# A change to a kernel

A Trainium2 kernel in raw Bass. Each change is traced through the code before it is run; then its result is given, and at the end why.

## The inputs

From the reference program:

~~~python
D_MODEL = 1024
BATCH = 1
SEQ = 256
DEPTH = 4
N_MIXERS = 3
N_GDN = (DEPTH + 2) // 3
N_SB = (DEPTH + 1) // 3
N_DSA = DEPTH // 3
D_FF = 2816
NORM_EPS = 1e-6
ROPE_THETA = 500000.0
Q_BLOCK = 128
GDN_HEADS = 8
GDN_HEAD_DIM = 128
GDN_DIM = GDN_HEADS * GDN_HEAD_DIM
GDN_CONV = 4
GDN_CHUNK = 64
GDN_IN = 4 * GDN_DIM + 2 * GDN_HEADS
SB_HEADS = 8
SB_HEAD_DIM = 128
SB_DIM = SB_HEADS * SB_HEAD_DIM
DSA_HEADS = 8
DSA_Q_RANK = 384
DSA_KV_RANK = 256
DSA_ROPE_DIM = 32
DSA_NOPE_DIM = 96
DSA_QK_DIM = DSA_ROPE_DIM + DSA_NOPE_DIM
DSA_V_DIM = 128
DSA_IDX_HEADS = 8
DSA_IDX_DIM = 64
DSA_TOPK_MAX = 256
DSA_IN = DSA_Q_RANK + DSA_KV_RANK + DSA_ROPE_DIM + DSA_IDX_DIM + DSA_IDX_HEADS
DEPTH_2 = 2
GRID_W = 64
CTX_LEN = 256
N_SUB = 3
NA_HEADS = 8
NA_HEAD_DIM = 64
NA_KH = 8
NA_KW = 16
ML_HEADS = 4
ML_HEAD_DIM = 128
ML_CHUNK = 128
ROPE_THETA_2 = 10000.0
SG_CHUNK = 128
SG_WIDTH = 2048
SG_GROUPS = 8
NA_WIDTH = NA_HEADS * NA_HEAD_DIM
ML_WIDTH = ML_HEADS * ML_HEAD_DIM
def setup_inputs(seed=0):
    out = dict(first_inputs(seed))
    for name, value in second_inputs(seed + 1).items():
        if name != "x":
            out[name + "_2"] = value
    return out
def setup_inputs(seed=0):
    import zlib
    import numpy as np
    out = dict(_drawn_inputs(seed))
    spreads = {}
    factors = {'dsa_cq_norm': 3.309,
     'dsa_ckv_norm': 8.0,
     'dsa_kidx_norm': 3.391,
     'na_rpb_2': 47.613,
     'ml_head_g_2': 8.0,
     'sg_ln_g_2': 8.0,
     'sg_ln_b_2': 40.959,
     'sg_b_s_2': 3.888}
    for name, (base, spread) in spreads.items():
        noise = np.random.default_rng([zlib.crc32(name.encode()), seed]).standard_normal(out[name].shape)
        drawn = base * np.exp(spread * noise) if base else spread * noise
        out[name] = jnp.asarray(drawn.astype(out[name].dtype))
    for name, factor in factors.items():
        out[name] = (out[name] * factor).astype(out[name].dtype)
    return out
~~~

## The kernel

This version passes the check below. Parts that the changes do not touch are left out, as marked.

~~~python
import math
import concourse.bass as bass
from concourse import mybir
from contextlib import ExitStack
FP32 = mybir.dt.float32
FP32R = mybir.dt.float32r
ALU = mybir.AluOpType
ACT = mybir.ActivationFunctionType
AX = mybir.AxisListType
P = 128
D = 1024
KD = D // P
# ... lines 13 to 16 left out
CH = 256
# ... lines 18 to 34 left out
def places():
    out, loads, mixer_loads, norms, ffns, updates = [], 0, 0, 0, 0, 0
    for kind, n in PLAN:
        layer = sum(k in ("gdn", "sb", "dsa") for k, _ in PLAN[:len(out)])
        out.append(dict(kind=kind, n=n, load=loads, mixer_load=mixer_loads, norm=norms, layer=layer, ffn=ffns,
                        update=updates))
# ... lines 41 to 56 left out
C_IDENT = 0
# ... lines 58 to 111 left out
def build(nc, A, out):
# ... lines 113 to 117 left out
    with ExitStack() as shared:
        hT = shared.enter_context(nc.sbuf_tensor("hT", [P, KD, T], FP32))
# ... lines 120 to 136 left out
    pieces.at = PARTS - 2 * GU_SLOTS * GU - 2 * UPB * D - 2 * UPB * T - KD * T
# ... lines 138 to 156 left out
    ps = ctx.enter_context(nc.psum_tensor("ps", [P, 8, PB], FP32))
    ident = consts[:, C_IDENT:C_IDENT + P]
# ... lines 159 to 165 left out
    load_used = sem("load_used")
# ... lines 167 to 187 left out
    dve_step = sem("dve_step")
# ... lines 189 to 200 left out
    def wait_slot_free(sp, load):
        before = load - RING
        if before < 0:
            return
        at = [at for at in PLACES if at["load"] <= before and LOADS[at["kind"]]][-1]
# ... lines 206 to 217 left out
        else:
            before -= OWN_SIGNAL.get(at["kind"], 0)
            sp.wait_ge(load_used, at["mixer_load"] + before - at["load"] + 1)
# ... lines 221 to 224 left out
    QUARTERS = [(t, h, slice(h * PB, (h + 1) * PB)) for t in range(TT) for h in range(2)]
# ... lines 226 to 243 left out
    def square_act(act, at, q, k=0, src=x_sb):
        n = at["norm"] + k
        t, h, cols = QUARTERS[q]
        if src is not x_sb:
# ... lines 248 to 250 left out
            else:
                act.wait_ge(ctx_ready, q + 1)
                if at["update"]:
                    act.wait_ge(x_ready, NQ * at["update"])
        elif at["update"]:
            act.wait_ge(x_ready, NQ * (at["update"] - 1) + q + 1)
# ... lines 257 to 262 left out
    def norm_act(act, at, k=0, src=x_sb):
# ... lines 264 to 268 left out
    def norm_pool(pool, at, k=0):
# ... lines 270 to 275 left out
    def scale_dve(q, src, row=False):
        t, h, cols = QUARTERS[q]
# ... lines 278 to 287 left out
    def scale_rows(dve, at, t, src=x_sb):
# ... lines 289 to 305 left out
    def norm_dve(dve, at, after, src=x_sb):
# ... lines 307 to 320 left out
    def modulated(q, c, scale, shift, dst):
        t, h, _ = QUARTERS[q]
# ... lines 323 to 325 left out
    def modulate_dve(dve, at, q, scale, shift, k=0, dst=None):
# ... lines 327 to 338 left out
    def quarter_modulate_act(act, at, q, scale, shift, dst=None):
# ... lines 340 to 344 left out
    def quarter_copy(eng, at, q):
        t, h, _ = QUARTERS[q]
# ... lines 347 to 350 left out
        else:
            nc.scalar.activation(dst, turned_ps(q), ACT.Copy).then_inc(h_shifted, 1)
# ... lines 353 to 360 left out
    def norm_pe(pe, at, t, k=0):
# ... lines 362 to 429 left out
    def ffn_load(sp, at, first, it=None):
# ... lines 431 to 479 left out
    def gu_upper_act(act, at, j, it=None):
# ... lines 481 to 485 left out
        nc.scalar.activation(blocks(gu_hi[:, f % GU_SLOTS, :]), gu_raw(g, j), ACT.Copy).then_inc(gu_upper, 1)
    def down_upper_act(act, at, j, it=None):
# ... lines 488 to 490 left out
        nc.scalar.activation(down_hi[:, f % UPB, :], down_raw(g, j), ACT.Copy).then_inc(down_upper, 1)
    def gu_lower_dve(dve, at, j, it=None):
        g, f = at["load"] + j // 2, NFT * at["ffn"] + j
        dve.wait_ge(gu_upper, count(f + 1, it, 2 * RING))
        nc.vector.tensor_tensor(blocks(gu_lo[:, f % GU_SLOTS, :]), gu_raw(g, j), blocks(gu_hi[:, f % GU_SLOTS, :]),
                                ALU.subtract).then_inc(gu_lower, 1)
    def down_lower_dve(dve, at, j, it=None):
# ... lines 498 to 501 left out
    def table(name):
        nc.scalar.preload_act_table_set(name)
    def split_first_act(act, at):
# ... lines 505 to 507 left out
        if last in MIXERS:
# ... lines 509 to 512 left out
            else:
                act.wait_ge(load_used, at["mixer_load"])
# ... lines 515 to 521 left out
    def ffn_pe(pe, at):
        f0 = NFT * at["ffn"]
        step = 2 * RING
# ... lines 525 to 552 left out
        def quarter(i, q, first, last):
            t, h, cols = QUARTERS[q]
# ... lines 555 to 558 left out
            nc.tensor.matmul(dst, a_u, w_u[:, cols], start=first, stop=False, skip_group_check=True)
            nc.tensor.matmul(dst, a_u, w_l[:, cols], start=False, stop=False, skip_group_check=True)
            return nc.tensor.matmul(dst, a_l, w_u[:, cols], start=False, stop=last, skip_group_check=True)
        norm_pe(pe, at, 0)
        mod_rest_pe(pe, at)
        if at["n"] == CTX_FFN:
            pe.wait_ge(mod_ready, 1)
            pe.wait_ge(x_ready, NQ * (at["update"] - 1) + 2)
# ... lines 567 to 570 left out
        if last_step(at) in MIXERS:
            if at["n"] >= 8:
                pe.wait_ge(x_ready, NQ * (at["update"] - 1) + 3)
            spin(14, 2)
        elif at["n"] < 8 and at["update"]:
            spin(4)
        elif at["n"] == 11:
            pe.wait_ge(x_ready, NQ * (at["update"] - 1) + 3)
# ... lines 579 to 583 left out
        elif at["n"] < 8:
            spin(2)
        elif at["n"] == CTX_FFN:
            pe.wait_ge(x_ready, NQ * (at["update"] - 1) + 3)
            spin(20, 2)
        elif at["n"] == CTX_FFN + 1:
# ... lines 590 to 597 left out
        for i in range(2, tiles0):
# ... lines 599 to 601 left out
            if i == 2 and at["n"] >= 8:
                gate_wait_pe(pe, at)
                if at["n"] in (CTX_FFN, CTX_FFN + 1):
                    pe.wait_ge(*((x_ready, NQ * at["update"]) if at["n"] == CTX_FFN else (ctx_ready, NQ)))
# ... lines 606 to 634 left out
    def ffn_act(act, at):
        if at is PLACES[0]:
            table("silu_and_others")
# ... lines 638 to 646 left out
        for q, (t, h, _) in enumerate(QUARTERS):
            if at["n"] < 8:
                act.wait_ge(turned, NQ * at["norm"] + q + 1)
            elif h == 0:
# ... lines 651 to 654 left out
            nc.scalar.activation(h_hi[:, 4 * h:4 * h + 4, t * P:(t + 1) * P], turned_ps(q), ACT.Copy)\
# ... lines 656 to 673 left out
    def ffn_tiles(eng, at, tile, gu_split, down_split, more=None):
# ... lines 675 to 697 left out
    def ffn_modulation(at):
        layer, j, cond, _ = GATES["ffn", at["n"]]
        return amp[:, 3 * layer + j + 6 * cond, :], mod_cols(layer, 3 * j, cond)
    def ffn_dve(dve, at):
        n, f0 = at["n"], NFT * at["ffn"]
        if not (last_step(at) in MIXERS or at is PLACES[0]):
            split_first_dve(dve, at)
        def lower_rows(t):
            if n >= 8:
                modulate_dve(dve, at, 2 * t, *ffn_modulation(at))
            for q in (2 * t, 2 * t + 1):
                h = q % 2
                dve.wait_ge(h_upper, NQ * at["ffn"] + q + 1)
                part_ = (slice(None), slice(4 * h, 4 * h + 4), slice(t * P, (t + 1) * P))
                nc.vector.tensor_tensor(h_lo[part_], turned_ps(q), h_hi[part_], ALU.subtract).then_inc(h_split, 1)
# ... lines 713 to 718 left out
        def tile(i, it):
# ... lines 720 to 727 left out
            nc.vector.tensor_tensor(a_lo[:, i % UPB, :], a, a_hi[:, i % UPB, :], ALU.subtract).then_inc(act_done, 1)
# ... lines 729 to 734 left out
        elif n == CTX_FFN:
# ... lines 736 to 744 left out
    def add_to_x(dve, at, done, dst, factor, row=None, signal=None):
        for q, (t, h, cols) in enumerate(QUARTERS):
            dve.wait_ge(*done[q])
            src = ps[:, q, :]
            if row is not None:
                gated = xn[:, t, cols] if signal is None else silu[:, 0:2, :].rearrange("p a b -> p (a b)")
                if signal is not None and q:
                    dve.wait_ge(signal, q)
                dve_steps.done(dve, nc.vector.tensor_tensor(gated, src, row[:, cols], ALU.mult))
                src = gated
            nc.vector.scalar_tensor_tensor(out=dst[:, t, cols], in0=src, scalar=factor, in1=dst[:, t, cols],
                                           op0=ALU.mult, op1=ALU.add).then_inc(signal or x_ready, 1)
            scale_next(dve, at, q)
    GH = 8
# ... lines 759 to 776 left out
    MIX_IN = {"gdn": 4, "sb": GH, "dsa": GH, "even": 4, "sgu": 0}
    def mix_in_before(at):
        return sum(MIX_IN[a["kind"]] for a in MIXERS[:MIXERS.index(at)])
    def w_out_sp(sp, at, first, w, tiles=KD, per_load=4):
        w_v = w.rearrange("(k p) d -> p k d", p=P)
        for n in range(tiles // per_load):
            g = at["load"] + first + n
            wait_slot_free(sp, g)
            for m, (a, b) in enumerate(((0, 1), (1, 2), (2, per_load))):
                sp.dma_start(slot(g)[:, a * D:b * D].rearrange("p (k d) -> p k d", d=D),
                             w_v[:, per_load * n + a:per_load * n + b, :]).then_inc(load_done[g % RING], 16)
    def w_out_pe(pe, at, first, lhs, tiles=KD, per_load=4):
        if lhs is hT:
            pe.wait_ge(mix_in_ready, mix_in_before(at) + MIX_IN[at["kind"]])
        def matmul(k, q):
            t, h, _ = QUARTERS[q]
            g = at["load"] + first + k // per_load
            col = (k % per_load) * D + h * PB
            return nc.tensor.matmul(ps[:, q, :], lhs[:, k, t * P:(t + 1) * P], slot(g)[:, col:col + PB],
                                    start=(k == 0), stop=(k == tiles - 1), skip_group_check=True)
        for k in range(tiles - per_load):
# ... lines 798 to 801 left out
            if k % per_load == per_load - 1:
                ins.then_inc(load_used, 1)
        wait_loaded(pe, at["load"] + first + tiles // per_load - 1)
        for q in range(NQ):
            for k in range(tiles - per_load, tiles):
                ins = matmul(k, q)
            ins.then_inc(mix_out_done if q < NQ - 1 else load_used, 1)
    def w_out_done(dve, at):
        split_first_dve(dve, next_step(at))
        end = (load_used, at["mixer_load"] + LOADS[at["kind"]] - OWN_SIGNAL.get(at["kind"], 0))
        before = (NQ - 1) * MIXERS.index(at)
        return [(mix_out_done, before + q + 1) for q in range(NQ - 1)] + [end]
    def bc_last(ap, n):
        return ap[:, :, None].to_broadcast([P, ap.shape[1], n])
    def bc_mid(ap, n):
        return ap[:, None, :].to_broadcast([P, n, ap.shape[1]])
    def col(name, n=P):
        return consts[:, name:name + n]
    NQKV, LEVELS = 24, 7
    HG = 2
    GW = 4 * P
    car = Carve()
    g_tok = car.take(TT, 3 * D)
    g_T = car.take(16, T)
    g_z = car.take(TT, D)
    g_W, g_C0 = (car.take(HG, GW) for _ in range(2))
    g_V, g_QK = (car.take(TT * HG, GW) for _ in range(2))
    g_S = car.take(GH, P)
    gate_row = sb("gate_row", [P, D])
    g_C = [g_C0[:, 0, :], g_C0[:, 1, :], gate_row[:, 0:GW], gate_row[:, GW:2 * GW]]
    g_L = hT[:, :, :].rearrange("p k t -> p (k t)").rearrange("p (g c) -> p g c", c=GW)
    g_Ti = xn[:, :, :].rearrange("p t d -> p (t d)").rearrange("p (g c) -> p g c", c=GW)
    g_sq = g_T[:, 0:8, :].rearrange("p c t -> p (c t)")
    g_osq = g_W[:, :, :].rearrange("p g c -> p (g c)")
# ... lines 836 to 838 left out
    g_beta = g_small[:, 32:48]
# ... lines 840 to 858 left out
    gdn_z = sem("gdn_z")
# ... lines 860 to 865 left out
    gdn_T = sem("gdn_T")
    gdn_kd = sem("gdn_kd")
    gdn_prep = sem("gdn_prep")
    gdn_D = sem("gdn_D")
    gdn_E = sem("gdn_E")
    gdn_L = sem("gdn_L")
    gdn_C = sem("gdn_C")
    gdn_Wps = sem("gdn_Wps")
    gdn_W = sem("gdn_W")
    gdn_TV = sem("gdn_TV")
    gdn_V = sem("gdn_V")
    gdn_ks = sem("gdn_ks")
    gdn_r = sem("gdn_r")
    gdn_ups = sem("gdn_ups")
    gdn_u = sem("gdn_u")
    gdn_Sps = sem("gdn_Sps")
    gdn_S = sem("gdn_S")
    gdn_ops = sem("gdn_ops")
    gdn_o = sem("gdn_o")
    gdn_on = sem("gdn_on")
    gdn_oT = sem("gdn_oT")
# ... lines 887 to 892 stand in the diff
    def at_merge(j, t, lv, hg):
        return len(MERGES) * HG * j + MERGES.index((t, lv)) * HG + hg + 1
    def gdn_sp_(sp, at):
        w = A["gdn_w_in"][at["n"]].rearrange("(k p) c -> p k c", p=P)
        def cols(g, n, c, width=CH):
            return sp.dma_start(part(g, n)[:, 0:KD * width].rearrange("p (k c) -> p k c", k=KD),
                                w[:, :, c:c + width])
        for n in range(4):
            g = at["load"] + n
            wait_slot_free(sp, g)
            for m in range(3):
                cols(g, m, (3 * n + m) * CH).then_inc(load_done[g % RING], 16)
        g = at["load"] + 4
        wait_slot_free(sp, g)
        for m in range(3):
            cols(g, m, 3 * D + m * CH).then_inc(load_done[g % RING], 16)
        g = at["load"] + 5
        wait_slot_free(sp, g)
        cols(g, 0, 3 * D + 3 * CH).then_inc(load_done[g % RING], 16)
        cols(g, 1, 4 * D, 16).then_inc(load_done[g % RING], 32)
        w_out_sp(sp, at, 6, A["gdn_w_out"][at["n"]])
        next_row_sp(sp, at)
    def gdn_pe(pe, at):
# ... lines 916 to 918 left out
        def turn(c):
# ... lines 920 to 922 left out
            for t in range(TT):
                ins = nc.tensor.transpose(ps[:, 4 + c % 3, t * P:(t + 1) * P],
                                          silu[:, c % 3, t * P:(t + 1) * P], ident)
# ... lines 926 to 958 left out
        def z(q):
# ... lines 960 to 967 left out
            if q == 2:
                ins.then_inc(load_used, 1)
        def to_rows(t):
            pe.wait_ge(gdn_n, TT * j + t + 1)
            for q in range(4):
                n = 4 * t + q
                if n >= 2:
                    pe.wait_ge(gdn_T, 8 * j + n - 1)
                for c in range(4):
                    ins = nc.tensor.transpose(ps[:, 4 + n % 2, c * P:(c + 1) * P],
                                              g_tok[:, t, (4 * q + c) * P:(4 * q + c + 1) * P], ident)
                ins.then_inc(gdn_Tps, 1)
        def spread(g):
            t, hg = GROUPS[g]
            if g:
                pe.wait_ge(gdn_D, 4 * j + g)
            for h4 in range(4):
                h = 8 * t + 4 * hg + h4
# ... lines 986 to 991 stand in the diff
        for t in range(TT):
            nc.tensor.matmul(ps[:, 7, 64 + 8 * t:72 + 8 * t], col(C_UPPER), g_g[:, 8 * t:8 * t + 8],
                             start=True, stop=True)
        nc.tensor.matmul(ps[:, 7, 80:88], col(C_ONES), g_g[:, 0:8], start=True, stop=True).then_inc(gdn_gates, 1)
        spread(0)
        to_rows(0)
        z(2)
# ... lines 999 to 1018 stand in the diff
            now = SCHED.index((t, lv))
            last = SCHED[now - 1] if now else None
            for hg in range(HG):
                g = HG * t + hg
                pe.wait_ge(gdn_C, at_level(j, t, lv, hg))
                if lv:
# ... lines 1025 to 1033 stand in the diff
        def merge(t, lv):
            last = MERGES.index((t, lv)) - 1
            for hg in range(HG):
                g = HG * t + hg
                pe.wait_ge(gdn_W, at_merge(j, t, lv, hg))
                if last >= 0:
# ... lines 1040 to 1049 stand in the diff
            if lv:
                merge(t, lv)
        def solve(t, hg):
            bank = 6 if t == 0 else 4
            for h, cs in four(hg):
                ins = nc.tensor.matmul(ps[:, bank + hg, cs], g_V[:, HG * t + hg, cs],
                                       g_tok[:, t, 2 * D + h * P:2 * D + (h + 1) * P], start=True, stop=True)
            ins.then_inc(gdn_ups, 1)
        def inner(t, hg):
            for h, cs in four(hg):
                ins = nc.tensor.matmul(ps[:, 2 + hg, cs], g_QK[:, HG * t + hg, cs],
                                       g_tok[:, t, 2 * D + h * P:2 * D + (h + 1) * P], start=True, stop=True)
            ins.then_inc(gdn_ops, 1)
        for hg in range(HG):
            pe.wait_ge(gdn_V, at_level(j, 0, LEVELS - 1, hg))
            pe.wait_ge(gdn_L, 4 * (j + 1))
            solve(0, hg)
        wide_level(1, LEVELS - 1)
        pe.wait_ge(gdn_kd, j + 1)
        for hg in range(HG):
            pe.wait_ge(gdn_u, 4 * j + hg + 1)
            for h, cs in four(hg):
                ins = nc.tensor.matmul(ps[:, 6 + hg, cs], g_tok[:, 0, D + h * P:D + (h + 1) * P],
                                       g_tok[:, 0, 2 * D + h * P:2 * D + (h + 1) * P], start=True, stop=True)
            ins.then_inc(gdn_Sps, 1)
        for hg in range(HG):
            pe.wait_ge(gdn_V, at_level(j, 1, LEVELS - 2, hg))
            inner(0, hg)
        merge(1, LEVELS - 1)
        for hg in range(HG):
            pe.wait_ge(gdn_S, 2 * j + hg + 1)
            for h, cs in four(hg):
                nc.tensor.matmul(ps[:, hg, cs], g_T[:, h, P:T], g_S[:, h, :], start=True, stop=True)
                ins = nc.tensor.matmul(ps[:, 6 + hg, cs], g_T[:, GH + h, P:T], g_S[:, h, :], start=True, stop=True)
            ins.then_inc(gdn_ks, 1)
        for hg in range(HG):
            pe.wait_ge(gdn_V, at_level(j, 1, LEVELS - 1, hg))
            pe.wait_ge(gdn_r, 2 * j + hg + 1)
            solve(1, hg)
        for hg in range(HG):
# ... lines 1090 to 1092 left out
        def out_rows(t):
            pe.wait_ge(gdn_on, TT * j + t + 1)
            for h in range(2):
                for c in range(4):
                    ins = nc.tensor.transpose(ps[:, 4 + 2 * t + h, c * P:(c + 1) * P],
                                              xn[:, t, (4 * h + c) * P:(4 * h + c + 1) * P], ident)
                ins.then_inc(gdn_oT, 1)
        def out_matmul(k, q):
            t, h, _ = QUARTERS[q]
# ... lines 1102 to 1118 left out
        ins.then_inc(load_used, 1)
        for q in (2, 3):
            for k in range(4, KD):
                ins = out_matmul(k, q)
            ins.then_inc(mix_out_done if q == 2 else load_used, 1)
    def heads_to_hT_pe(pe, src, ready, before, turned_sem):
        for t in range(TT):
            pe.wait_ge(ready, before + t + 1)
            for h in range(2):
                for c in range(4):
                    ins = nc.tensor.transpose(ps[:, 4 + 2 * t + h, c * P:(c + 1) * P],
                                              src[:, t, (4 * h + c) * P:(4 * h + c + 1) * P], ident)
                ins.then_inc(turned_sem, 1)
    def gdn_act(act, at):
# ... lines 1133 to 1136 left out
        def tap(c):
# ... lines 1138 to 1140 left out
            nc.scalar.activation(aT[:, c % 3, :], ps[:, c % 3, 0:T], ACT.Copy,
# ... lines 1142 to 1147 left out
        def to_tok(c):
            act.wait_ge(gdn_flip, NQKV * j + c + 1)
            nc.scalar.activation(g_tok[:, :, c * P:(c + 1) * P],
                                 ps[:, 4 + c % 3, 0:T].rearrange("p (t c) -> p t c", t=TT), ACT.Copy)\
# ... lines 1152 to 1159 left out
        def z_half(h):
            table("silu_and_others")
            for t in range(TT):
                act.wait_ge(gdn_zps, 4 * j + 2 * h + t + 1)
                nc.scalar.activation(g_z[:, t, h * PB:(h + 1) * PB], ps[:, 2 * t + h, :], ACT.Silu).then_inc(gdn_z, 1)
        def to_rows(t):
            for q in range(4):
                n = 4 * t + q
                act.wait_ge(gdn_Tps, 8 * j + n + 1)
                nc.scalar.activation(g_T[:, 4 * q:4 * q + 4, t * P:(t + 1) * P],
                                     ps[:, 4 + n % 2, :].rearrange("p (c i) -> p c i", c=4), ACT.Copy).then_inc(gdn_T, 1)
        def decay(g):
            act.wait_ge(gdn_D, 4 * j + g + 1)
            nc.scalar.activation(g_QK[:, g, :], g_QK[:, g, :], ACT.Exp)
            nc.scalar.activation(g_V[:, g, :], g_V[:, g, :], ACT.Exp, scale=-1.0).then_inc(gdn_E, 1)
        table("natural_log_exp_and_others")
        act.wait_ge(gdn_gates, 6 * j + 1)
        nc.scalar.activation(g_beta, ps[:, 7, 0:32].rearrange("p (t c) -> p t c", t=TT)[:, :, 0:8], ACT.Exp,
                             scale=-1.0)
        act_steps.done(act, nc.scalar.activation(g_t1, g_in, ACT.Abs))
        act_steps.done(act, nc.scalar.activation(g_t2, g_t1, ACT.Exp, scale=-1.0))
        nc.scalar.activation(g_A, g_rows[:, j, 8:16], ACT.Exp)
        nc.scalar.activation(g_t1, g_t2, ACT.Ln, bias=1.0).then_inc(gdn_gates, 1)
        act.wait_ge(gdn_gates, 6 * j + 5)
        nc.scalar.activation(g_kd, g_t2[:, 0:8], ACT.Exp)
        nc.scalar.activation(g_eg, g_gc, ACT.Exp).then_inc(gdn_gates, 1)
        decay(0)
        to_rows(0)
# ... lines 1188 to 1203 stand in the diff
                nc.scalar.activation(g_tok[:, t, 2 * D + hg * GW:2 * D + (hg + 1) * GW],
                                     ps[:, (6 if t == 0 else 4) + hg, :], ACT.Copy).then_inc(gdn_u, 1)
        for t, lv in MERGES[:-1]:
            copy_W(t, lv)
        copy_u(0)
        copy_W(*MERGES[-1])
        for hg in range(HG):
            act.wait_ge(gdn_Sps, 2 * j + hg + 1)
            nc.scalar.activation(g_S[:, 4 * hg:4 * hg + 4, :], ps[:, 6 + hg, :].rearrange("p (h c) -> p h c", c=P),
                                 ACT.Copy).then_inc(gdn_S, 1)
        copy_u(1)
        for q, (t, h, _) in enumerate(QUARTERS):
            act.wait_ge(gdn_oT, 4 * j + q + 1)
            nc.scalar.activation(hT[:, 4 * h:4 * h + 4, t * P:(t + 1) * P], turned_ps(q), ACT.Copy,
                                 scale=g_ng[:, j:j + 1]).then_inc(mix_in_ready, 1)
    def gdn_dve(dve, at):
# ... lines 1220 to 1222 left out
        step = dve_steps.done
# ... lines 1224 to 1234 left out
        def wide(ap):
            return ap.rearrange("p (h c) -> p h c", c=P)
# ... lines 1237 to 1241 left out
        def unit(t):
            dve.wait_ge(gdn_rs, 4 * j + t + 1)
            qk = g_tok[:, t, 0:2 * D].rearrange("p (c d) -> p c d", d=P)
            nc.vector.tensor_tensor(qk, qk, bc_last(g_ss[:, 16 * t:16 * t + 16], P), ALU.mult).then_inc(gdn_n, 1)
        def values(t):
            v = g_tok[:, t, 2 * D:3 * D].rearrange("p (h d) -> p h d", d=P)
            step(dve, nc.vector.tensor_tensor(v, v, bc_last(g_beta[:, 8 * t:8 * t + 8], P), ALU.mult))
# ... lines 1249 to 1261 stand in the diff
        gates = ps[:, 7, 0:32].rearrange("p (t c) -> p t c", t=TT)
        nc.vector.tensor_tensor(g_in.rearrange("p (t h) -> p t h", t=TT), gates[:, :, 8:16],
                                bc_mid(g_rows[:, j, 0:8], TT), ALU.add).then_inc(gdn_gates, 1)
        squares(1)
        dve.wait_ge(gdn_gates, 6 * j + 2)
        step(dve, nc.vector.tensor_scalar(g_beta, g_beta, 1.0, None, ALU.add))
        step(dve, nc.vector.reciprocal(g_beta, g_beta))
        step(dve, nc.vector.scalar_tensor_tensor(out=g_g, in0=g_in, scalar=0.0, in1=g_t1, op0=ALU.max, op1=ALU.add))
        nc.vector.scalar_tensor_tensor(out=g_g.rearrange("p (t h) -> p t h", t=TT),
                                       in0=g_g.rearrange("p (t h) -> p t h", t=TT), scalar=-1.0,
                                       in1=bc_mid(g_A, TT), op0=ALU.mult, op1=ALU.mult).then_inc(gdn_gates, 1)
# ... lines 1273 to 1276 left out
        nc.vector.tensor_tensor(g_t2[:, 0:8], ps[:, 7, 80:88], g_gc[:, 0:8], ALU.subtract).then_inc(gdn_gates, 1)
        differences(0)
        unit(1)
        values(1)
        differences(1)
        dve.wait_ge(gdn_gates, 6 * j + 6)
        step(dve, nc.vector.scalar_tensor_tensor(out=g_nb, in0=g_beta[:, 8:16], scalar=-1.0, in1=g_eg[:, 8:16],
                                                 op0=ALU.mult, op1=ALU.mult))
        differences(2)
# ... lines 1286 to 1318 stand in the diff
            nc.vector.tensor_copy(xn[:, 0, hg * GW:(hg + 1) * GW], ps[:, 2 + hg, :]).then_inc(gdn_o, 1)
        update(*SCHED[-1])
        def out_squares(t):
            dve.wait_ge(gdn_o, 4 * j + 2 * t + 2)
            if t == 0:
                dve.wait_ge(gdn_V, at_level(j, 1, LEVELS - 1, HG - 1))
            step(dve, nc.vector.tensor_tensor(g_osq, xn[:, t, :], xn[:, t, :], ALU.mult))
            nc.vector.tensor_reduce(g_oss[:, 8 * t:8 * t + 8], g_osq.rearrange("p (c d) -> p c d", d=P), AX.X, ALU.add)\
                .then_inc(gdn_ss, 1)
            dve.wait_ge(gdn_ss, 4 * j + 2 + t + 1)
        def out_gate(t):
            dve.wait_ge(gdn_rs, 4 * j + 2 + t + 1)
            step(dve, nc.vector.tensor_tensor(wide(xn[:, t, :]), wide(xn[:, t, :]),
                                              bc_last(g_oss[:, 8 * t:8 * t + 8], P), ALU.mult))
            nc.vector.tensor_tensor(xn[:, t, :], xn[:, t, :], g_z[:, t, :], ALU.mult).then_inc(gdn_on, 1)
        out_squares(0)
        for hg in range(HG):
            o = xn[:, 1, hg * GW:(hg + 1) * GW]
            dve.wait_ge(gdn_ks, 2 * j + hg + 1)
            v = wide(g_tok[:, 1, 2 * D + hg * GW:2 * D + (hg + 1) * GW])
            step(dve, nc.vector.tensor_tensor(wide(g_C[hg]), wide(ps[:, 6 + hg, :]),
                                              bc_last(g_nb[:, 4 * hg:4 * hg + 4], P), ALU.mult))
            nc.vector.tensor_tensor(wide(o), wide(ps[:, hg, :]), bc_last(g_eg[:, 8 + 4 * hg:12 + 4 * hg], P), ALU.mult)
            nc.vector.tensor_tensor(v, v, wide(g_C[hg]), ALU.add).then_inc(gdn_r, 1)
        out_gate(0)
        for hg in range(HG):
# ... lines 1345 to 1351 left out
    def gdn_pool(pool, at):
# ... lines 1353 to 1360 left out
        for t, lv in SCHED:
            for hg in range(HG):
                g = HG * t + hg
                pool.wait_ge(gdn_L, 4 * j + g + 1)
                if lv == 1:
                    pool.wait_ge(gdn_V, at_level(j, t, 0, hg))
                if lv:
                    pool.wait_ge(gdn_Wps, at_level(j, t, lv - 1, hg))
                nc.gpsimd.tensor_tensor(g_C[g].rearrange("p (h c) -> p h c", c=P),
                                        g_L[:, g, :].rearrange("p (h c) -> p h c", c=P),
                                        bc_mid(col(C_BLOCK + lv * P), 4), ALU.mult).then_inc(gdn_C, 1)
# ... lines 1372 to 1379 left out
    s_t, s_lb, s_lf, s_att = (car.take(3, SC) for _ in range(4))
# ... lines 1381 to 1401 left out
    def sb_pe(pe, at):
# ... lines 1403 to 1410 left out
        for q in range(12):
# ... lines 1412 to 1421 left out
            for i in range(2):
# ... lines 1423 to 1427 left out
                else:
# ... lines 1429 to 1432 left out
                    if i == 1 and q in (8, 11):
                        ins.then_inc(load_used, 1)
        pe.wait_ge(sb_qks, 16)
        def scores(h):
            if h >= 2:
                pe.wait_ge(sb_lf, h - 1)
            nc.tensor.matmul(ps[:, h % 2, 0:T], s_qk[:, GH + h, 0:P], s_qk[:, h, :], start=True, stop=True)
            nc.tensor.matmul(ps[:, h % 2, T:SC], s_qk[:, GH + h, P:T], s_qk[:, h, P:T], start=True, stop=True)\
                .then_inc(sb_z, 1)
        def sums(h):
# ... lines 1443 to 1447 left out
            nc.tensor.matmul(bank[:, T:SC], ident, col(C_SBNEG), start=False, stop=True)
            nc.tensor.matmul(bank[:, 0:T], col(C_LOWER), lf[:, 0:T], start=True, stop=False)
            nc.tensor.matmul(bank[:, 0:P], ident, col(C_SBNEG), start=False, stop=False)
# ... lines 1451 to 1462 left out
        for i in range(1, GH + 3):
            if i - 1 < GH:
                sums(i - 1)
            if i + 1 < GH:
# ... lines 1467 to 1470 left out
    def sb_act(act, at):
        table("natural_log_exp_and_others")
        norm_copy_act(act, at)
        for c in range(16):
            act.wait_ge(sb_qk, c + 1)
            nc.scalar.activation(s_qk[:, c, :], ps[:, c % 4, 0:T], ACT.Copy,
                                 scale=float(P) ** -0.5 if c < GH else 1.0).then_inc(sb_qks, 1)
        for i in range(GH + 4):
            if i < GH:
# ... lines 1480 to 1486 left out
            if 2 <= i <= GH + 1:
# ... lines 1488 to 1490 left out
            if i >= 4:
                h = i - 4
                act.wait_ge(sb_o, h + 1)
                nc.scalar.activation(hT[:, h, :], ps[:, 4 + h % 2, 0:T], ACT.Copy).then_inc(mix_in_ready, 1)
    def sb_dve(dve, at):
        norm_copy_dve(dve, at)
        dve.wait_ge(load_used, at["mixer_load"] + 2)
# ... lines 1498 to 1501 left out
        for i in range(GH + 1):
            if i < GH:
# ... lines 1504 to 1510 left out
                nc.vector.scalar_tensor_tensor(out=lb, in0=z, scalar=0.0, in1=t, op0=ALU.min, op1=ALU.subtract)
# ... lines 1512 to 1523 left out
    DIN, NOPE, TOPK = QR + KVR + RD + IDX + IH, P - RD, 64
    NEG, TAKEN = -1e30, -3e38
    O_KV, O_R, O_I, O_W = QR, QR + KVR, QR + KVR + RD, QR + KVR + RD + IDX
# ... lines 1527 to 1532 left out
    d_qT = car.take(GH, T)
    d_kT = car.take(GH, T)
# ... lines 1535 to 1597 left out
    def dsa_pe(pe, at):
# ... lines 1599 to 1603 left out
        def w_in(t, side):
            cols = (slice(0, O_KV), slice(O_KV, DIN))[side]
            for k in range(KD):
                ins = nc.tensor.matmul(ps[:, 2 * side + t, 0:cols.stop - cols.start], hT[:, k, t * P:(t + 1) * P],
                                       w[:, k, cols], start=(k == 0), stop=(k == KD - 1))
            ins.then_inc(dsa_p if (t, side) != (1, 1) else load_used, 1)
        def turn_latents(tiles):
            for n in tiles:
                src = d_p[:, :, n * P:(n + 1) * P] if n < 5 else d_k[:, :, :]
                for t in range(TT):
                    ins = nc.tensor.transpose(ps[:, 4 + n // 2, (n % 2) * T + t * P:(n % 2) * T + (t + 1) * P],
                                              src[:, t, :], ident)
# ... lines 1616 to 1642 left out
        for n in range(4):
            t, half = divmod(n, 2)
            for c in range(4):
                h = 4 * half + c
                ins = nc.tensor.transpose(ps[0:IDX, n, c * P:(c + 1) * P], d_qi[:, t, h * IDX:(h + 1) * IDX], ident)
# ... lines 1648 to 1679 left out
        q_product(1, 1, wq[:, :, PB:D]).then_inc(load_used, 1)
        pe.wait_ge(dsa_ks, 4)
        for n in range(4):
# ... lines 1683 to 1685 left out
            ins.then_inc(dsa_v if n < 3 else load_used, 1)
# ... lines 1687 to 1724 left out
    def dsa_act(act, at):
# ... lines 1726 to 1728 left out
        for n in range(4):
# ... lines 1730 to 1732 left out
            else:
                act.wait_ge(load_used, at["mixer_load"] + 1)
# ... lines 1735 to 1775 left out
        act.wait_ge(load_used, at["mixer_load"] + 2)
        copy_q(1, (0, 1))
        for n in range(4):
            if n < 3:
                act.wait_ge(dsa_v, n + 1)
            else:
                act.wait_ge(load_used, at["mixer_load"] + 3)
# ... lines 1783 to 1786 left out
        for i in range(GH + 4):
# ... lines 1788 to 1794 left out
            if 2 <= i < GH + 2:
# ... lines 1796 to 1799 left out
                nc.scalar.activation(d_pT[:, h % 3, :], ps[:, h % 2, 0:SC], ACT.Copy).then_inc(dsa_pts, 1)
            if i >= 4:
                h = i - 4
                act.wait_ge(dsa_o, h + 1)
                nc.scalar.activation(hT[:, h, :], ps[:, 5 + h % 2, 0:T], ACT.Copy).then_inc(mix_in_ready, 1)
# ... lines 1805 to 1821 left out
        def step(ins):
            dve_steps.done(dve, ins)
# ... lines 1824 to 1877 left out
        for t, cols in ((0, slice(0, P)), (1, slice(P, SC))):
# ... lines 1879 to 1909 left out
        def step(ins):
            pool_steps.done(pool, ins)
# ... lines 1912 to 1954 left out
    GATES = {("ffn", 8): (0, 0, 1, 0.5), ("ffn", 9): (0, 0, 0, 0.5), ("even", 0): (0, 1, 0, 1.0),
# ... lines 1956 to 1963 left out
    def gate_pe(pe, at):
        layer, j, cond, _ = GATES[at["kind"], at["n"]]
# ... lines 1966 to 1978 left out
    def mod_pool(pool, at):
# ... lines 1980 to 1994 left out
        if at["update"]:
            pool.wait_ge(x_ready, NQ * at["update"])
# ... lines 1997 to 2065 left out
    def final_sp(sp, at):
        if at["n"]:
            for t in range(TT):
                sp.wait_ge(x_ready, NQ * at["update"] + 2 * t + 2)
                sp.dma_start(out[0, t * P:(t + 1) * P, :], x_sb[:, t, :]).then_inc(out_done, 16)
    def final_act(act, at):
        for t in range(TT):
            act.wait_ge(x_ready, NQ * (at["update"] - 1) + 2 * t + 2)
# ... lines 2074 to 2106 left out
    def sgu_sp(sp, at):
        sp.wait_ge(x_ready, NQ * at["update"])
# ... lines 2109 to 2169 left out
        w_out_pe(pe, at, 6, sg_u, tiles=SGT)
# ... lines 2171 to 2190 left out
    def sgu_dve(dve, at):
        step = dve_steps.done
# ... lines 2193 to 2198 left out
        for t in range(TT):
            step(dve, nc.vector.tensor_reduce(sg_mean[:, t:t + 1], sg_v[:, t, :], AX.X, ALU.add))
            step(dve, nc.vector.tensor_scalar(sg_mean[:, 2 + t:3 + t], sg_mean[:, t:t + 1], 1.0 / SGW, None, ALU.mult))
            nc.vector.tensor_scalar(sg_v[:, t, :], sg_v[:, t, :], sg_mean[:, 2 + t:3 + t], None,
                                    ALU.subtract).then_inc(sgu_cen, 1)
# ... lines 2204 to 2299 left out
    def even_products():
        made = []
        def add(q, side):
# ... lines 2303 to 2307 left out
            for i in range(2):
                cols = slice(c * CH, (c + 1) * CH)
# ... lines 2310 to 2338 left out
    def even_sp(sp, at):
        final = [a for a in PLACES if a["kind"] == "final"][0]
        sp.wait_ge(x_ready, NQ * (final["update"] + 1))
# ... lines 2342 to 2375 left out
    def even_pe(pe, at):
# ... lines 2377 to 2422 left out
        def update(s, d):
            n = 2 * s + d
            pe.wait_ge(ml_ka, n + 1)
            if n == 0:
                pe.wait_ge(ml_Ts, 4)
                pe.wait_ge(even_s, VALUES)
            else:
                pe.wait_ge(ml_C, n)
            for h in range(MH):
                ins = nc.tensor.matmul(ps[:, 4 + h // 2, (h % 2) * MX:(h % 2 + 1) * MX], e_ka[:, n % 2, h * P:(h + 1) * P],
                                       e_vb[:, TILE[d][s], h, 0:MX], start=True, stop=True)
            ins.then_inc(ml_U, 1)
# ... lines 2435 to 2548 left out
    def even_act(act, at):
# ... lines 2550 to 2552 left out
        def to_columns(n):
            act.wait_ge(ml_T, n + 1)
            nc.scalar.activation((e_qT if n < 2 else e_kT)[:, :, (n % 2) * P:(n % 2 + 1) * P],
                                 ps[:, 4 + n, :].rearrange("p (h c) -> p h c", c=P), ACT.Copy).then_inc(ml_Ts, 1)
# ... lines 2557 to 2562 left out
        def turned_weights(n):
            act.wait_ge(ml_R, 3 * n + 2)
            nc.scalar.activation(e_sT[:, n % 2, :], ps[:, 2, :], ACT.Copy).then_inc(ml_we2, 1)
        for n, (q, _, _, _, dst, func, factor) in enumerate(EVEN):
# ... lines 2567 to 2594 left out
        for u in range(units + 4):
# ... lines 2596 to 2601 left out
            if 2 <= u <= units + 1:
# ... lines 2603 to 2606 left out
                nc.scalar.activation(e_pT[:, v % 2, :], ps[:, 3 + v % 2, :], ACT.Copy).then_inc(even_pts, 1)
# ... lines 2608 to 2614 left out
    def even_dve(dve, at):
        step = dve_steps.done
# ... lines 2617 to 2635 left out
        step(dve, nc.vector.scalar_tensor_tensor(out=e_gl, in0=e_ga, scalar=0.0, in1=e_gl,
                                                 op0=ALU.min, op1=ALU.subtract))
# ... lines 2638 to 2667 left out
        nc.vector.tensor_tensor(e_at[:, 0:24], e_we[:, 0:24], e_mb[:, 8:32], ALU.subtract).then_inc(ml_gates, 1)
        dve.wait_ge(ml_exps, 2)
        def heads(ap, w=P):
# ... lines 2671 to 2677 left out
        def update(s, d):
            n = 2 * s + d
            c = slice(8 * s + 4 * d, 8 * s + 4 * d + 4)
            if n:
                dve.wait_ge(ml_U, n)
            nc.vector.tensor_tensor(heads(e_ka[:, n % 2, :]), heads(e_kb[:, TILE[d][s], :]), bc_last(e_at[:, c], P),
                                    ALU.mult)\
                .then_inc(ml_ka, 1)
            state = e_C[:, 4 * d:4 * d + 4, 0:MX]
            if s:
                step(dve, nc.vector.tensor_tensor(state, state, bc_last(e_ap[:, c], MX), ALU.mult))
            dve.wait_ge(ml_U, n + 1)
            if s:
                ins = nc.vector.tensor_tensor(pairs(state), pairs(state), two_banks(4), ALU.add)
            else:
                ins = nc.vector.tensor_copy(pairs(state), two_banks(4))
            ins.then_inc(ml_C, 1)
            dve.wait_ge(ml_C, n + 1)
# ... lines 2696 to 2801 left out
    with nc.Block() as block:
        @block.sync
        def _(sp):
# ... lines 2805 to 2813 left out
        def _(act):
# ... lines 2815 to 2817 left out
        def _(dve):
# ... lines 2819 to 2821 left out
        def _(pool):
# ... lines 2823 to 2826 left out
        def _(pe):
# ... lines 2828 to 2848 left out
~~~

## The check

Each version is built for the chip and then run in the instruction-level simulator with its race detector on. The run must end, and the outputs must be finite and agree with the reference within bounds. A version can fail by a data race, a semaphore race, a deadlock, NaN or inf, wrong values, a read of memory that it has not written, or a refusal by the build. The simulator fills memory that was never written with NaN and refuses most reads of bytes that still belong to an earlier tile. The race detector takes semaphore waits and drains, with what follows from them, as order. Queue order serves between TensorE's matmuls and transposes, except in the row-tile case below; on another engine it does not order a compute instruction's write after an earlier compute instruction's read, whatever the distance. It also counts as data races, when nothing orders them, two engines on one PSUM bank and 32-partition quadrant, reads included; two matmuls from different row tiles of one tiling mode into one bank and quadrant; and two Pool instructions in which different Q7 cores both read or both write the same 16 partitions, the cores being counted from each operand's start partition. A wait on an engine's compute instruction covers its earlier compute instructions. Most reads of SBUF or PSUM bytes last written under another tensor's name are refused, padding included.

## Change 1, to the kernel above

~~~diff
--- before.py
+++ after.py
@@ -887,6 +887,10 @@
     LAG = 1
     SCHED = [(t, step - LAG * t) for step in range(LEVELS + LAG) for t in range(TT) if 0 <= step - LAG * t < LEVELS]
     GROUPS = [(t, hg) for t in range(TT) for hg in range(HG)]
+    HALF = P // 2
+    def level_part(ap, lv):
+        heads = ap.rearrange("p (h c) -> p h c", c=P)
+        return heads[0:HALF, :, HALF:P] if lv == LEVELS - 1 else heads
     def at_level(j, t, lv, hg):
         return len(SCHED) * HG * j + SCHED.index((t, lv)) * HG + hg + 1
     MERGES = [(t, lv) for t, lv in SCHED if lv]
@@ -986,6 +990,19 @@
                 ins = nc.tensor.matmul(ps[:, 6, h4 * P:(h4 + 1) * P], g_g[:, h:h + 1].to_broadcast([P, P]),
                                        col(C_UPPER), start=True, stop=True)
             ins.then_inc(gdn_prep, 1)
+        def group(g):
+            t, hg = GROUPS[g]
+            pe.wait_ge(gdn_T, 8 * j + 4 * (t + 1))
+            if t == 0:
+                pe.wait_ge(gdn_z, 4 * j + 2 * hg + 2)
+            else:
+                pe.wait_ge(gdn_D, 4 * (j + 1))
+            for h4 in range(4):
+                h, cs = 4 * hg + h4, slice(h4 * P, (h4 + 1) * P)
+                q_h, k_h = (g_T[:, h + o, t * P:(t + 1) * P] for o in (0, GH))
+                nc.tensor.matmul(ps[:, 4 * t + hg, cs], k_h, k_h, start=True, stop=True)
+                ins = nc.tensor.matmul(ps[:, 4 * t + 2 + hg, cs], k_h, q_h, start=True, stop=True)
+            ins.then_inc(load_used if g == 3 else gdn_prep, 1)
         z(0)
         z(1)
         pe.wait_ge(gdn_gates, 6 * j + 3)
@@ -999,20 +1016,11 @@
         spread(1)
         to_rows(1)
         spread(2)
+        group(0)
         z(3)
         spread(3)
-        for g, (t, hg) in enumerate(GROUPS):
-            pe.wait_ge(gdn_T, 8 * j + 4 * (t + 1))
-            if t == 0:
-                pe.wait_ge(gdn_z, 4 * j + 2 * hg + 2)
-            else:
-                pe.wait_ge(gdn_D, 4 * (j + 1))
-            for h4 in range(4):
-                h, cs = 4 * hg + h4, slice(h4 * P, (h4 + 1) * P)
-                q_h, k_h = (g_T[:, h + o, t * P:(t + 1) * P] for o in (0, GH))
-                nc.tensor.matmul(ps[:, 4 * t + hg, cs], k_h, k_h, start=True, stop=True)
-                ins = nc.tensor.matmul(ps[:, 4 * t + 2 + hg, cs], k_h, q_h, start=True, stop=True)
-            ins.then_inc(load_used if g == 3 else gdn_prep, 1)
+        for g in range(1, 4):
+            group(g)
         def four(hg):
             return [(4 * hg + h4, slice(h4 * P, (h4 + 1) * P)) for h4 in range(4)]
         def wide_level(t, lv):
@@ -1025,9 +1033,13 @@
                     pe.wait_ge(gdn_V, at_level(j, t, lv - 1, hg))
                 if last is not None and last[1] == 0:
                     pe.wait_ge(gdn_V, at_level(j, *last, hg))
-                for _, cs in four(hg):
+                for h4, (_, cs) in enumerate(four(hg)):
                     if lv == 0:
                         ins = nc.tensor.transpose(ps[:, hg, cs], g_C[g][:, cs], ident)
+                    elif lv == LEVELS - 1:
+                        low, high = slice(h4 * P, h4 * P + HALF), slice(h4 * P + HALF, (h4 + 1) * P)
+                        ins = nc.tensor.matmul(ps[0:HALF, hg, high], g_C[g][HALF:P, low], g_V[HALF:P, g, high],
+                                               start=True, stop=True)
                     else:
                         ins = nc.tensor.matmul(ps[:, hg, cs], g_C[g][:, cs], g_V[:, g, cs], start=True, stop=True)
                 ins.then_inc(gdn_Wps, 1)
@@ -1040,10 +1052,14 @@
                     pe.wait_ge(gdn_V, at_level(j, *MERGES[last], hg))
                 else:
                     pe.wait_ge(gdn_L, 4 * j + HG + hg + 1)
-                for _, cs in four(hg):
+                for h4, (_, cs) in enumerate(four(hg)):
                     if lv < LEVELS - 1:
                         nc.tensor.matmul(ps[:, 2 + hg, cs], g_W[:, hg, cs], g_Ti[:, g, cs], start=True, stop=True)
-                    ins = nc.tensor.matmul(ps[:, 4 + hg, cs], g_Ti[:, g, cs], g_W[:, hg, cs], start=True, stop=True)
+                        ins = nc.tensor.matmul(ps[:, 4 + hg, cs], g_Ti[:, g, cs], g_W[:, hg, cs], start=True, stop=True)
+                    else:
+                        low, high = slice(h4 * P, h4 * P + HALF), slice(h4 * P + HALF, (h4 + 1) * P)
+                        ins = nc.tensor.matmul(ps[0:HALF, 4 + hg, high], g_Ti[0:HALF, g, low], g_W[0:HALF, hg, high],
+                                               start=True, stop=True)
                 ins.then_inc(gdn_TV, 1)
         for t, lv in SCHED[:-1]:
             wide_level(t, lv)
@@ -1188,16 +1204,19 @@
         z_half(0)
         to_rows(1)
         table("natural_log_exp_and_others")
-        for g in range(1, 4):
-            decay(g)
+        decay(1)
+        decay(2)
         z_half(1)
+        table("natural_log_exp_and_others")
+        decay(3)
         def copy_W(t, lv):
             last = MERGES.index((t, lv)) - 1
             for hg in range(HG):
                 act.wait_ge(gdn_Wps, at_level(j, t, lv, hg))
                 if last >= 0:
                     act.wait_ge(gdn_TV, at_merge(j, *MERGES[last], hg))
-                nc.scalar.activation(g_W[:, hg, :], ps[:, hg, :], ACT.Copy).then_inc(gdn_W, 1)
+                nc.scalar.activation(level_part(g_W[:, hg, :], lv), level_part(ps[:, hg, :], lv), ACT.Copy)\
+                    .then_inc(gdn_W, 1)
         def copy_u(t):
             for hg in range(HG):
                 act.wait_ge(gdn_ups, 4 * j + 2 * t + hg + 1)
@@ -1249,13 +1268,40 @@
         def differences(g):
             t, hg = GROUPS[g]
             cols = slice(8 * t + 4 * hg, 8 * t + 4 * hg + 4)
-            dve.wait_ge(gdn_prep, 7 * j + g + 1)
+            dve.wait_ge(gdn_prep, 7 * j + (g + 1 if g < 3 else 5))
             step(dve, nc.vector.tensor_tensor(wide(g_V[:, g, :]), wide(ps[:, 6, :]), bc_last(g_gc[:, cols], P),
                                               ALU.subtract))
             step(dve, nc.vector.tensor_tensor(wide(g_QK[:, g, :]), wide(g_V[:, g, :]), bc_mid(col(C_EARLIER), 4),
                                               ALU.add))
             nc.vector.tensor_tensor(wide(g_V[:, g, :]), wide(g_V[:, g, :]), bc_mid(col(C_CNEG), 4), ALU.subtract)\
                 .then_inc(gdn_D, 1)
+        def group(g):
+            t, hg = GROUPS[g]
+            cols = slice(8 * t + 4 * hg, 8 * t + 4 * hg + 4)
+            if g < 3:
+                dve.wait_ge(gdn_prep, 7 * j + (4 if g == 0 else 5 + g))
+            else:
+                dve.wait_ge(load_used, at["mixer_load"] + 2)
+            dve.wait_ge(gdn_E, 4 * j + g + 1)
+            step(dve, nc.vector.tensor_tensor(wide(g_V[:, g, :]), wide(g_V[:, g, :]), bc_last(g_beta[:, cols], P),
+                                              ALU.mult))
+            nc.vector.tensor_tensor(g_L[:, g, :], g_V[:, g, :], ps[:, 4 * t + hg, :], ALU.mult).then_inc(gdn_L, 1)
+            step(dve, nc.vector.tensor_tensor(g_QK[:, g, :], g_QK[:, g, :], ps[:, 4 * t + 2 + hg, :], ALU.mult))
+        def update(t, lv):
+            for hg in range(HG):
+                g = HG * t + hg
+                Ti, V = g_Ti[:, g, :], g_V[:, g, :]
+                if lv == 0:
+                    dve.wait_ge(gdn_Wps, at_level(j, t, lv, hg))
+                    step(dve, nc.vector.tensor_tensor(wide(V), bc_mid(ident, 4), wide(ps[:, hg, :]), ALU.subtract))
+                    nc.vector.tensor_tensor(wide(Ti), bc_mid(ident, 4), wide(g_C[g]), ALU.subtract)\
+                        .then_inc(gdn_V, 1)
+                else:
+                    dve.wait_ge(gdn_TV, at_merge(j, t, lv, hg))
+                    if lv < LEVELS - 1:
+                        step(dve, nc.vector.tensor_tensor(Ti, Ti, ps[:, 2 + hg, :], ALU.subtract))
+                    V = level_part(V, lv)
+                    nc.vector.tensor_tensor(V, V, level_part(ps[:, 4 + hg, :], lv), ALU.subtract).then_inc(gdn_V, 1)
         dve.wait_ge(gdn_tok, NQKV * (j + 1))
         squares(0)
         dve.wait_ge(gdn_gps, j + 1)
@@ -1286,33 +1332,13 @@
         dve.wait_ge(gdn_Tps, 8 * j + 4)
         k0 = g_tok[:, 0, D:2 * D].rearrange("p (h d) -> p h d", d=P)
         nc.vector.tensor_tensor(k0, k0, bc_last(g_kd, P), ALU.mult).then_inc(gdn_kd, 1)
+        group(0)
         differences(3)
-        for g, (t, hg) in enumerate(GROUPS):
-            cols = slice(8 * t + 4 * hg, 8 * t + 4 * hg + 4)
-            if g < 3:
-                dve.wait_ge(gdn_prep, 7 * j + 4 + g + 1)
-            else:
-                dve.wait_ge(load_used, at["mixer_load"] + 2)
-            dve.wait_ge(gdn_E, 4 * j + g + 1)
-            step(dve, nc.vector.tensor_tensor(wide(g_V[:, g, :]), wide(g_V[:, g, :]), bc_last(g_beta[:, cols], P),
-                                              ALU.mult))
-            nc.vector.tensor_tensor(g_L[:, g, :], g_V[:, g, :], ps[:, 4 * t + hg, :], ALU.mult).then_inc(gdn_L, 1)
-            step(dve, nc.vector.tensor_tensor(g_QK[:, g, :], g_QK[:, g, :], ps[:, 4 * t + 2 + hg, :], ALU.mult))
-        def update(t, lv):
-            for hg in range(HG):
-                g = HG * t + hg
-                Ti, V = g_Ti[:, g, :], g_V[:, g, :]
-                if lv == 0:
-                    dve.wait_ge(gdn_Wps, at_level(j, t, lv, hg))
-                    step(dve, nc.vector.tensor_tensor(wide(V), bc_mid(ident, 4), wide(ps[:, hg, :]), ALU.subtract))
-                    nc.vector.tensor_tensor(wide(Ti), bc_mid(ident, 4), wide(g_C[g]), ALU.subtract)\
-                        .then_inc(gdn_V, 1)
-                else:
-                    dve.wait_ge(gdn_TV, at_merge(j, t, lv, hg))
-                    if lv < LEVELS - 1:
-                        step(dve, nc.vector.tensor_tensor(Ti, Ti, ps[:, 2 + hg, :], ALU.subtract))
-                    nc.vector.tensor_tensor(V, V, ps[:, 4 + hg, :], ALU.subtract).then_inc(gdn_V, 1)
-        for t, lv in SCHED[:-1]:
+        group(1)
+        update(*SCHED[0])
+        group(2)
+        group(3)
+        for t, lv in SCHED[1:-1]:
             update(t, lv)
         for hg in range(HG):
             dve.wait_ge(gdn_ops, 4 * j + hg + 1)
~~~

### Trace

1. The hunks in order.
 - `HALF`, `level_part`: a view of partitions 0:64, columns 64:128 of each head, when lv is 6.
 - PE `group(g)`: the old loop body as a function. It touches banks 4t+hg and 4t+2+hg, `gdn_prep` and `load_used`.
 - PE order: `group(0)` now stands before `z(3)` and `spread(3)`; groups 1 to 3 follow.
 - `wide_level` at lv 6: a 64x64 matmul, operands from partitions 64:128, output to ps[0:64, hg, high].
 - `merge` at lv 6: 64x64, operands from partitions 0:64, output to ps[0:64, 4+hg, high].
 - ACT: decay(1), decay(2), z_half(1), table, decay(3); `copy_W` goes through `level_part`.
 - DVE `differences(3)` waits for prep 5; `group` becomes a function and `update` moves up, with a partial last update.
 - DVE order: group(0), differences(3), group(1), update(0,0), group(2), group(3), then SCHED[1:-1].

2. `gdn_prep` counts with j=0. PE increments: spread(0)=1, spread(1)=2, spread(2)=3, group(0)=4, spread(3)=5, group(1)=6, group(2)=7. Group(3) increments `load_used`. DVE waits: differences 0..2 for 1, 2, 3; group(0) for 4; differences(3) for 5; group(1) for 5+1=6; group(2) for 7. Each number names its producer, and the total stays 7 per layer. All increments are on PE, so no other engine can meet a wait early.

3. Can the new order deadlock? PE group(0) needs `gdn_T` 4 (ACT to_rows(0)) and `gdn_z` 2 (z_half(0)). Both are fed by z(0), z(1) and PE to_rows(0), which come earlier. DVE group(0) needs prep 4 and `gdn_E` 1 from decay(0). ACT decay(2) needs `gdn_D` 3, from differences(2), which precedes DVE group(0) and needs prep 3. z_half(1) needs z(3), which PE reaches after group(0) and which waits for none of DVE's groups in the printed lines. decay(3) needs D 4, from differences(3), on prep 5, on spread(3), on D 3. PE group(2) needs D 4. DVE update(0,0) needs `gdn_Wps` 1 and 2, from wide_level(0,0), after PE group(3) and after `gdn_C` 1 and 2. Pool makes those from `gdn_L` 1 and 2, which DVE groups 0 and 1 give before the update. No cycle appears.

4. PSUM banks. PE group(0) writes banks 0 and 2, which z_half(0) read; `pe.wait_ge(gdn_z, 4 * j + 2 * hg + 2)` gives 2 and closes it. z_half(1) reads banks 1 and 3, so z(3) cannot meet DVE group(0), which reads banks 0 and 2. Group(1) takes banks 1 and 3 after z=4. Groups 2 and 3 take 4/6 and 5/7 after D=4, which covers the read of bank 6 by differences(3). wide_level(0,0) writes bank 0 after C(0), which follows L 1, the read of bank 0; bank 1 goes likewise through L 2. The first merge writes banks 2 and 4 after L 3, and banks 3 and 5 after L 4; these come after the QK reads of groups 0 and 1.

5. SBUF under the moved DVE work. Which buffer does group(0) write? `nc.vector.tensor_tensor(g_L[:, g, :], g_V[:, g, :], ps[:, 4 * t + hg, :], ALU.mult)`. `g_L = hT[:, :, :].rearrange("p k t -> p (k t)").rearrange("p (g c) -> p g c", c=GW)` with GW=512 and T=256, so g_L[:, 0] is hT[:, 0:2, :], the first two K-tiles of the normalised input.
 Who still reads hT? The gate projection z(0)..z(3) contracts the layer's input against loads 4 and 5 (columns 3D onward), KD tiles each. The body of `z` is left out. In the printed code, `w_in` in the dsa mixer reads `hT[:, k, t * P:(t + 1) * P]` for its projection. The gdn carve (g_tok, g_T, g_z, g_W, g_C0, g_V, g_QK, g_S) holds no other copy of the input, and xn holds rows, not columns. So z(3) appears to read hT[:, k, ...] for k=0..7.

6. What orders z(3)'s reads with DVE group(0)'s write of hT[:, 0:2, :]? Before the change, DVE group(0) waited for `7 * j + 4 + g + 1` = 5, incremented by the PE group(0) that stood after z(3). A wait on an engine's compute instruction covers its earlier compute instructions, so z(3) was covered. Now DVE group(0) waits for 4, from the PE group(0) before z(3). Its other wait, `gdn_E` 1, comes from decay(0), and the earlier `gdn_Tps` 4 comes from to_rows(0). All are issued before z(3). The later edge that covers z(3) is prep 5, taken by differences(3), which stands after group(0) in DVE order. The write of g_L[:, 0] is thus unordered with z(3)'s read of K-tiles 0 and 1. PE starts z(3) just after group(0), while DVE multiplies g_V by beta and then writes L. Whatever the timing, no semaphore joins the two.

7. Do the other groups share this? Group(1) waits for prep 6, which is after z(3); its L is safe. Groups 2 and 3 are later still. Only group 0 is exposed.

8. update(0,0) before group(2). It overwrites g_V[:, 0] and g_V[:, 1]. The L product read them on DVE earlier, and the `step` on QK that follows each L product covers it. g_Ti lies in xn; its earlier readers belong to the norm, before the projections. `gdn_V` counts stay in SCHED order.

9. Last level algebra. C is nonzero at rows 64:128, columns 0:64 of each head, and V is upper triangular. W[low, high] = C[high, low]^T V[high, high], which is the printed matmul, both operands at partitions 64:128. Next comes Ti[low, low]^T W[low, high], both at partition 0. The omitted blocks are zero. `copy_W` writes partitions 0:64, high columns, exactly what merge reads, and the update subtracts the same part. Row tile 64 writes bank hg and row tile 0 writes bank 4+hg, so the two never share a bank here. Start partitions 0 and 64 are legal by the Trainium skill's TensorE page on tile positions.

10. ACT tables. z_half loads the silu set, and `table("natural_log_exp_and_others")` stands again before decay(3), so Exp has its set.

11. Weighing. Counts, banks, half-tile algebra and liveness hold. The one fault is group(0)'s L product, written into hT with a wait that no longer covers z(3). It exists on every schedule, and the race detector should meet it before values are compared. The remaining doubt is that the body of `z` is left out, so its operand is inferred. The forecast is a data race on hT between VectorE and TensorE.

Verdict before the run: it fails with a data race (chance of passing: 13 in 100).

### Result

The version failed with a data race.

~~~text
RaceCondition: Single-core race (core 0)
WRITE(hT) without proper synchronization with prior op READ(hT) which is PE instruction #1776, but this WRITE is only synchronized with PE instructions through #1775.
Prior Instruction I-14728 :  PE Matmult out=[dt.float32@ps_set+768:[[4096, 128], [1, 256]]] in=[dt.float32@ring_set+6144:[[18432, 128], [1, 256]], dt.float32@hT_set:[[2048, 128], [1, 128]]] start_tensor_calc=True stop_tensor_calc=False tile_size=(128, 128) tile_position=(0, 0) 
Current Instruction I-5946 : DVE TensorTensor wait:S[dve_step]>=65 out=[dt.float32@hT_set:[[2048, 128], [1, 512]]] in=[dt.float32@arena_set+14336:[[19456, 128], [1, 512]], dt.float32@ps_set:[[4096, 128], [1, 512]]] op=AluOpType.mult  update:S[gdn_L]++1
~~~

## Trying a fix

Step 6 found it: DVE I-5946 is group(0)'s L product, writing hT from arena and PSUM bank 0. Its order ends at PE #1775. PE #1776 (I-14728), likely the first matmul of z(3), reads hT into bank 1, columns 256 to 511.

~~~diff
--- before.py
+++ after.py
@@ -1286,4 +1286,6 @@
             step(dve, nc.vector.tensor_tensor(wide(g_V[:, g, :]), wide(g_V[:, g, :]), bc_last(g_beta[:, cols], P),
                                               ALU.mult))
+            if g == 0:
+                dve.wait_ge(gdn_prep, 7 * j + 5)
             nc.vector.tensor_tensor(g_L[:, g, :], g_V[:, g, :], ps[:, 4 * t + hg, :], ALU.mult).then_inc(gdn_L, 1)
             step(dve, nc.vector.tensor_tensor(g_QK[:, g, :], g_QK[:, g, :], ps[:, 4 * t + 2 + hg, :], ALU.mult))
~~~

Count 5 of gdn_prep comes from spread(3), after z(3) in PE order, so the wait covers every read of hT there; the multiply by beta stays ahead of it. spread(3) needs only gdn_D 3, given by differences(2) before group(0), so no cycle arises. No count changes. Groups 1 to 3 already wait later. The remaining risk is a hidden fault in the half-tile last level or in left-out lines. Chance of passing: 88 in 100.

The patched version passed the check.

The run confirms that the added wait orders the write after `z(3)`; the patched version was not run on a chip. It cures the fault, but also holds group 0's L and QK products behind `spread(3)`, though only the L write has to follow `z(3)`; beta's multiply stays early. "spread(3) needs only gdn_D 3" names its own wait; PE's `group(0)` and `z(3)` also precede it. `z`'s body was guessed, as "likely" says. No other printed place needs mending.

## Why change 1 failed

The deciding rule comes from the check: a wait on an engine's compute instruction covers its earlier compute instructions; of that engine's later ones it covers none. Before change 1 the first group's L product waited for `gdn_prep` 5, raised by a PE group that stood after `z(3)`. Change 1 moved that PE group ahead of `z(3)` and lowered the wait to 4. The Trainium skill's architecture page calls unsynchronized access by independent engines a real hazard. On a chip, `z(3)` could therefore read L values as layer input; whether it does in a given run is a matter of timing.

The trace in hindsight. The forecast was right, and by the real cause; step 6 decided it.

Step 5 inferred that `z` reads `hT`, since the body of `z` is left out; the message settles that a PE matmul does. Step 9's zero blocks rest on the left-out contents of the `C_BLOCK` masks. The patched version keeps those half-tile lines and its values agreed, which settles them for the simulator.

To carry over. When a consumer group is moved ahead of other work on the producing engine and its semaphore count is lowered, check every buffer that the group overwrites, aliases such as `g_L` over `hT` included, for readers that only the old, later count covered.
